# A change to a kernel

A Trainium2 kernel in raw Bass. Each change is traced through the code before it is run; then its result is given, and at the end why.

## The inputs

From the reference program:

~~~python
D_MODEL = 1024
BATCH = 1
SEQ = 256
DEPTH = 2
HEAD_DIM = 64
ROPE_THETA = 10000.0
EPS = 1e-6
Q_BLOCK = 128
A_HEADS = 4
MOBA_BLOCK = 256
MOBA_TOPK = 3
B_HEADS = 8
B_KV_HEADS = 2
WINDOW = 128
C_HEADS = 4
C_HALF = HEAD_DIM // 2
N_BRANCH = 3
D_FF = 2816
CONV_W = 3
A_W = A_HEADS * HEAD_DIM
B_QW = B_HEADS * HEAD_DIM
B_KVW = B_KV_HEADS * HEAD_DIM
C_W = C_HEADS * HEAD_DIM
IN_SIZES = (A_W, A_W, A_W, B_QW, B_KVW, B_KVW, C_W, C_W, C_W, N_BRANCH * D_MODEL)
IN_COLS = sum(IN_SIZES)
SPLIT_POINTS = tuple(np.cumsum(IN_SIZES)[:-1].tolist())
RWKV_HEADS = 8
RWKV_HEAD_DIM = 64
RWKV_WIDTH = RWKV_HEADS * RWKV_HEAD_DIM
DECAY_LORA = 64
AAA_LORA = 64
GATE_LORA = 128
RWKV_GN_EPS = 64e-5
RWKV_COLS = 3 * RWKV_WIDTH + DECAY_LORA + AAA_LORA + GATE_LORA
CONF_WIDTH = 256
CONF_CONV_WIDTH = 31
CONF_COLS = 2 * CONF_WIDTH
SHORT_WIDTH = 256
SHORT_CONV_WIDTH = 3
SHORT_COLS = 3 * SHORT_WIDTH
N_BRANCHES = 3
GATE_COLS = N_BRANCHES * D_MODEL
N_EXPERTS = 8
TOP_K = 2
def setup_inputs(seed=0):
    out = dict(first_inputs(seed))
    for name, value in second_inputs(seed + 1).items():
        if name != "x":
            out[name + "_2"] = value
    return out
def setup_inputs(seed=0):
    import zlib
    import numpy as np
    out = dict(_drawn_inputs(seed))
    spreads = {}
    factors = {'qn_a': 7.883,
     'kn_a': 8.0,
     'qn_b': 8.0,
     'kn_b': 8.0,
     'sinks': 7.046,
     'qn_c': 3.396,
     'kn_c': 3.256,
     'subln': 3.274,
     'conv_b': 4.725,
     'rwkv_w2_2': 8.0,
     'rwkv_a0_2': 5.546,
     'rwkv_k_k_2': 43.535,
     'rwkv_k_a_2': 7.489,
     'rwkv_ln_g_2': 30.483,
     'rwkv_ln_b_2': 29.517,
     'conf_dw_b_2': 5.206,
     'conf_ln_g_2': 21.696,
     'conf_ln_b_2': 23.408}
    for name, (base, spread) in spreads.items():
        noise = np.random.default_rng([zlib.crc32(name.encode()), seed]).standard_normal(out[name].shape)
        drawn = base * np.exp(spread * noise) if base else spread * noise
        out[name] = __import__('jax').numpy.asarray(drawn.astype(out[name].dtype))
    for name, factor in factors.items():
        out[name] = (out[name] * factor).astype(out[name].dtype)
    return out
~~~

## The kernel

This version passes the check below. Parts that the changes do not touch are left out, as marked.

~~~python
from contextlib import ExitStack
import numpy as np
import concourse.bass as bass
from concourse import mybir
F32 = mybir.dt.float32
F32R = mybir.dt.float32r
ALU = mybir.AluOpType
ACT = mybir.ActivationFunctionType
AX = mybir.AxisListType
P = 128
SEQ = 256
TB = SEQ // P
D = 1024
KT = D // P
DEPTH = 2
FF = 2816
FJ = FF // 256
N_EXP = 8
MORE = 3
# ... lines 20 to 24 left out
ALPHA = (2.0 * DEPTH) ** 0.25
# ... lines 26 to 38 left out
FFN_0 = MIX2_0 + MIX2
MIX2_1 = FFN_0 + FFN
MOE_0 = MIX2_1 + MIX2
N_UNITS = MOE_0 + N_EXP * FFN
# ... lines 43 to 49 stand in the diff
    for j in range(FJ):
        order += [("gate", j), ("up", j)]
        if j:
            order.append(("down", j - 1))
    return order + [("down", FJ - 1)]
def moe_order():
    order = []
    for j in range(FJ):
        order += [("near", j), ("far", j)]
# ... lines 59 to 61 left out
BRANCHES = {"b1": [(c, b) for c in range(4) for b in (0, 1)] + [(c, 2) for c in range(4)],
            "b2": [(c, b) for c in range(4) for b in (1, 2)] + [(c, 0) for c in range(4)]}
FFN_UNIT = {key: n for n, key in enumerate(ffn_order())}
class Rotation:
    def __init__(self, early, late, turnover):
        self.at = [i % early if i < turnover else (i - turnover) % late for i in range(FFN)]
        assert [self.at[i] for i in range(-late, 0)] == list(range(late))
        self.uses = [self.at.count(b) for b in range(early)]
    def nth(self, i):
# ... lines 71 to 87 left out
MOE_UNIT = {key: n for n, key in enumerate(moe_order())}
class Names:
    def __init__(self):
        self.at, self.size = {}, 0
    def add(self, name, width):
        self.at[name] = (self.size, width)
# ... lines 94 to 113 left out
CST = const_names()
class Steps:
    def __init__(self, sem, known, where):
        self.sem, self.known, self.where = sem, known, where
        self.now, self.steps, self.kind, self.start = 0, {}, "once", 0
    def done(self, *key):
        key = self._named(key)
        self.now += 1
        self.steps[key] = (self.kind, self.now - self.start)
        return self.sem, 1
# ... lines 124 to 132 left out
    def of(self, *key):
        last = self._named(key)
        key = last if last in self.steps or last in self.known else key
        return self.sem, self._value(*(self.steps.get(key) or self.known.get(key, ("once", 1))))
    def before(self, *key):
        return self.sem, self._value(*self.known.get(key, ("turn", 1)), lag=1)
    def last(self):
        return self.sem, self._value(self.kind, self.now - self.start)
    def same(self, key, as_key):
        self.steps[self._named(key)] = self.steps[self._named(as_key)]
    def enter(self):
        self.kind, self.start = "turn", self.now
        self.steps["base"] = self.now
    def again(self):
        self.steps["per"] = self.now - self.start
        self.now = self.start
    def leave(self):
        self.kind, self.start = "after", self.now
# ... lines 151 to 156 stand in the diff
            return ctx.enter_context(nc.sbuf_tensor(name, [P, -(-width // 8) * 8], F32))[:, 0:width]
        where = {"turn": None, "turns": None, "last": False}
        def steps(name):
            return Steps(ctx.enter_context(nc.semaphore(name)), known.get(name, {}), where)
# ... lines 161 to 163 left out
        cst = sb("cst", CST.size)
        norm_rows = sb("norm_rows", 2 * D)
# ... lines 166 to 169 left out
        gates = sb("gates", 24 * SEQ)
# ... lines 171 to 175 left out
        Z = sb("Z", 21504)
        z_at = nc.sbuf_base - 4 * 21504
        def rounded(name, at, width, base=None):
# ... lines 179 to 200 left out
        banks = [ctx.enter_context(nc.psum_tensor(f"bank{i}", [P, 512], F32))[:, :] for i in range(8)]
# ... lines 202 to 204 left out
        def ct(name, i=0, n=None):
            a, w = CST.at[name]
            return cst[:, a + i:a + (w if n is None else i + n)]
        small_at = {}
        def sm(name, width):
            if name not in small_at:
                used = sum(w for _, w in small_at.values())
                assert used + width <= 512
                small_at[name] = (used, width)
            a, w = small_at[name]
            return small[:, a:a + w]
        s_swapped = [ctx.enter_context(nc.semaphore(f"halves_swapped{b}")) for b in range(2)]
        T = steps("matmul_done")
# ... lines 218 to 223 stand in the diff
        s_x = [ctx.enter_context(nc.semaphore(f"x{tb}_loaded")) for tb in range(TB)]
        s_norm_rows = ctx.enter_context(nc.semaphore("norm_rows_loaded"))
        s_group_rows = ctx.enter_context(nc.semaphore("group_rows_loaded"))
        s_out = ctx.enter_context(nc.semaphore("out_stored"))
# ... lines 228 to 233 stand in the diff
        def home(h):
            return ring[:, h * UNIT:(h + 1) * UNIT] if h < RING else Z[:, 13312 + (h - RING) * UNIT:13312 + (h - RING + 1) * UNIT]
        def slot(u):
# ... lines 237 to 368 left out
        xr = xres.rearrange("p (b n) -> p b n", b=TB)
        xk = xT.rearrange("p (k n) -> p k n", k=KT)
        yk = yT.rearrange("p (k n) -> p k n", k=KT)
        gk = gates.rearrange("p (k n) -> p k n", k=24)
        hid = gates[:, 0:1024].rearrange("p (b c n) -> p b c n", b=2, c=2)
        act = gates[:, 1024:2048].rearrange("p (b n) -> p b n", b=2)
        cg = gates[:, 2048:3072].rearrange("p (b c n) -> p b c n", b=2, c=2)
        cv = gates[:, 3072:4096].rearrange("p (b c n) -> p b c n", b=2, c=2)
        act_m, hid_m = (gates[:, a:a + 512].rearrange("p (b n) -> p b n", b=2) for a in (0, 512))
        y_hi, y_lo = rounded("y_hi", 1024, D, gates_at), rounded("y_lo", 1024 + D, D, gates_at)
        pick = gates[:, 3072:3328].rearrange("p (b n) -> p b n", b=TB)
# ... lines 380 to 391 stand in the diff
        wa, pg = rkv[:, 12, :], rkv[:, 13, :]
        conf = Z[:, 3584:4608].rearrange("p (t n) -> p t n", n=SEQ)
        short = Z[:, 4608:6144].rearrange("p (t n) -> p t n", n=SEQ)
        a_ = Z[:, 6144:7168].rearrange("p (t n) -> p t n", n=SEQ)
        b_ = Z[:, 7168:8192].rearrange("p (t n) -> p t n", n=SEQ)
        tm = Z[:, 8192:11264].rearrange("p (x b n) -> p x b n", x=3, b=TB)
        rwo = Z[:, 11264:12288].rearrange("p (b n) -> p b n", b=TB)
        gram = Z[:, 12288:14336].rearrange("p (h n) -> p h n", h=8)
        invs = [x.rearrange("p (h n) -> p h n", h=8) for x in (Z[:, 16384:16896], v_.rearrange("p t n -> p (t n)")[:, 512:1024])]
# ... lines 401 to 423 left out
        def grow(v, shape, axis):
            return v.unsqueeze(axis).broadcast_to(shape)
        def load_turns(eng):
            eng.wait_ge(*V.of("turns"))
            where["turns"] = eng.value_load(turn_cells[0:1, 0:1], min_val=N_EXP - 1, max_val=N_EXP - 1 + MORE)
        @block.sync
        def _(sp):
            x_rows, out_rows = (d.rearrange("(b p) n -> p b n", p=P) for d in (x_d, out_d))
            sp.dma_start(xr[:, 0, :], x_rows[:, 0, :]).then_inc(s_x[0], 16)
# ... lines 433 to 436 left out
            sp.dma_start(xr[:, 1, :], x_rows[:, 1, :]).then_inc(s_x[1], 16)
            n_main = {1: LAYER1, 2: 2 * LAYER1, 3: FFN_0 + FFN, 4: MOE_0}[n_stages]
            ffn_starts = [l * LAYER1 + N_IN1 + N_PROJ + N_OUT for l in range(DEPTH)] + [FFN_0]
            def swap_halves(l, i):
                c, m = QK_PAIRS[i]
                sp.wait_ge(*pair_copied(l, i))
                if i >= 2:
                    sp.wait_ge(*G.of("roped", l, i - 2))
# ... lines 445 to 464 left out
            if n_stages == 4:
# ... lines 466 to 472 left out
                def turn(n, peeled, expert, next_expert):
                    where["turn"] = n
                    for i in range(2, FFN + 2):
                        user = MOE_SLOT.last_user(i)
                        if user >= 2:
                            sp.wait_ge(*V.of("moe_lo", user))
                        elif peeled:
                            sp.wait_ge(*(V.of("first_lo", user) if user >= 0 else first_free(i)))
                        else:
                            sp.wait_ge(*V.before("moe_lo", user % FFN))
                        if i < FFN:
                            load(i, expert)
                        else:
                            load(i - FFN, next_expert)
# ... lines 487 to 507 left out
        def _(pe):
# ... lines 509 to 571 left out
            def rows_split(j, n, key):
                last = j == FJ - 1
# ... lines 574 to 613 left out
            def project_out(l, blk, u0):
                at = 8 * BRANCHES[blk][0][1]
                steps = [(n, c, tb, half) for n in range(2) for c in range(2) for tb in range(TB) for half in range(2)]
# ... lines 617 to 992 left out
            if n_stages == 4:
# ... lines 994 to 999 left out
                mm(three[:, 2, :], ct("ones"), sel[:, 1, 0:8], start=False, stop=True).then_inc(*T.done("places"))
# ... lines 1001 to 1007 left out
                def scatter(tb, out):
                    for half in range(2):
                        for y in (y_hi, y_lo):
                            r = mm(out[half], pickT[:, tb * P:(tb + 1) * P], y[:, half * 512:(half + 1) * 512],
                                   start=(y is y_hi), stop=(y is y_lo))
                    return r
                def turn(n, peeled, last=False):
                    where["turn"] = n
                    def up(kind, j):
# ... lines 1017 to 1019 left out
                        else:
                            pe.wait_ge(*(V.of("first_lo", i) if peeled else V.before("moe_lo", i)))
# ... lines 1022 to 1026 left out
                        r.then_inc(*T.done("moe_unit", i))
                        T.same((f"moe_{kind}", j), ("moe_unit", i))
                    def turn_hidden(j):
                        pe.wait_ge(*V.of("moe_hidden", j))
                        if j:
                            pe.wait_ge(*V.of("hT", j - 1))
# ... lines 1033 to 1047 stand in the diff
                                    r = mm(banks[half], a[:, j % 2, c * P:(c + 1) * P],
                                           moe_part(b, i)[:, c * D + half * 512:c * D + (half + 1) * 512],
                                           start=(j == 0 and c == 0 and a is hT_hi and b is w_hi),
                                           stop=(j == FJ - 1 and c == 1 and b is w_lo))
                        r.then_inc(*T.done("moe_unit", i))
                        T.same(("moe_down", j), ("moe_unit", i))
                    for j in range(FJ):
                        if j == 0:
                            pe.wait_ge(*(V.of("xe0", 0) if peeled else V.before("xe", 0)))
                        elif j >= 2:
                            pe.wait_ge(*V.of("moe_hidden", j - 2))
                        up("near", j)
# ... lines 1060 to 1078 stand in the diff
                            r.then_inc(*T.done("pickT"))
                        if j == 4 and not last:
                            pe.wait_ge(*V.of("pick"))
                            for tb in range(TB):
                                r = mm(banks[7][:, 256:257], pick[:, tb, :], ct("token", tb, 1), start=(tb == 0), stop=(tb == TB - 1))
# ... lines 1084 to 1090 stand in the diff
                            if k % 4 == 3:
                                r.then_inc(*T.done("gather", k // 4))
                    turn_hidden(FJ - 1)
# ... lines 1094 to 1096 left out
                turn(0, True)
# ... lines 1098 to 1103 left out
                pe.wait_ge(*V.of("pickT"))
                pe.wait_ge(*V.of("last_y", 1))
                for tb in range(TB):
                    scatter(tb, banks[2 + 4 * tb:4 + 4 * tb]).then_inc(*T.done("last_scattered", tb))
        @block.scalar
        def _(sc):
# ... lines 1110 to 1117 left out
            def x_block_out(tb, k):
# ... lines 1119 to 1121 left out
                act_(xk[:, k:k + 2, at], src, ACT.Copy).then_inc(*A.done("x_block", tb, k))
            def x_hi_out(tag, l, tb, gain, dst=x_hi, ks=range(KT)):
                for k in ks:
# ... lines 1125 to 1128 left out
                    if gain:
                        act_(dst[:, k, at], src[:, k % 2, :], ACT.Copy, scale=pr(gain, k)).then_inc(*A.done("x_hi", tag, l, tb, k))
                    elif k % 2:
                        act_(dst[:, k - 1:k + 1, at], src, ACT.Copy).then_inc(*A.done("x_hi", tag, l, tb, k))
            def tokens_out(tag, l, u):
                sc.wait_ge(*T.of("unit", u))
                act_(first_tokens, banks[3], ACT.Copy).then_inc(*A.done("first_tokens", tag, l))
            def out_split(o0, n, free):
# ... lines 1137 to 1139 left out
                act_(out_hi[n], slot(o0 + n), ACT.Copy).then_inc(*A.done("hi", o0 + n))
            def sum_split(blk, l, n):
                sc.wait_ge(*V.of("merged", blk, l, 8 + n))
                at = 8 * BRANCHES[blk][0][1] + 2 * n
                act_(sum_hi[:, 2 * n:2 * n + 2, :], gk[:, at:at + 2, :], ACT.Copy).then_inc(*A.done("sum_hi", blk, l, n))
            def ffn_split(f0, n):
# ... lines 1146 to 1148 left out
                act_(part(w_hi, n), slot(f0 + n), ACT.Copy).then_inc(*A.done("hi", f0 + n))
# ... lines 1150 to 1159 left out
            def rms_sum(tag, l, tb, half, ready):
# ... lines 1161 to 1164 left out
                if half:
                    sc.wait_ge(*A.last())
# ... lines 1167 to 1338 left out
            def mixer(l, u0):
# ... lines 1340 to 1411 left out
                for p in range(TB):
# ... lines 1413 to 1432 left out
                    for cc in range(2):
# ... lines 1434 to 1436 left out
                        act_(xs[ch, :], banks[0][ch, :], ACT.Copy).then_inc(*A.done("xs", l, c))
                        fill(sum(CHUNK_FILL[:2]))
                        sc.wait_ge(*T.of("o", l, c))
                        act_(rwo[ch, p, :], banks[2][ch, :], ACT.Copy).then_inc(*A.done("o", l, c))
# ... lines 1441 to 1472 left out
            if n_stages == 4:
                mixer(1, MIX2_1)
                for i in range(2):
                    sc.wait_ge(*moe_loaded(i, 0))
                    act_(moe_part(w_hi, i), moe_slot(i), ACT.Copy).then_inc(*A.done("first_hi", i))
# ... lines 1478 to 1481 left out
                for i in range(2):
                    sc.wait_ge(*T.of("gather0", i))
                    act_(flat(xe_hi[:, 4 * i:4 * i + 4, :]), banks[2 + i], ACT.Copy).then_inc(*A.done("xe0", i))
                def y_high(half, key):
                    act_(y_hi[:, half * 512:(half + 1) * 512], banks[half], ACT.Copy, scale=sm("slot_weight", 1)).then_inc(*key)
                def turn(n, peeled, last=False):
                    where["turn"] = n
                    order = moe_order()
                    def hT(j):
                        sc.wait_ge(*T.of("turned_hidden", j))
                        if j >= 2:
                            sc.wait_ge(*T.of("moe_down", j - 2))
                        elif not peeled:
# ... lines 1495 to 1506 stand in the diff
                            sc.wait_ge(*(moe_loaded(i, n) if i < FFN else moe_loaded(i - FFN, n + 1)))
                            user = MOE_PART.last_user(i)
                            if user >= 0:
                                sc.wait_ge(*T.of("moe_unit", user))
                            elif not peeled:
                                sc.wait_ge(*T.before("moe_unit", user % FFN))
                            act_(moe_part(w_hi, at), moe_slot(at), ACT.Copy).then_inc(*A.done("moe_hi", at))
                        kind, j = order[i - 2]
                        if kind == "far":
                            sc.wait_ge(*T.of("moe_far", j))
                            if j >= 2:
                                sc.wait_ge(*V.of("moe_hidden", j - 2))
                            elif not peeled:
                                sc.wait_ge(*V.before("moe_hidden", FJ - 1))
# ... lines 1521 to 1529 stand in the diff
                            for x in range(0 if last else 2):
                                sc.wait_ge(*T.of("gather", x))
                                act_(flat(xe_hi[:, 4 * x:4 * x + 4, :]), banks[2 + x], ACT.Copy).then_inc(*A.done("xe", x))
                            hT(FJ - 1)
                A.enter()
                turn(0, True)
                A.again()
                load_turns(sc)
                with sc.Fori(1, where["turns"]) as n:
                    turn(n, False)
# ... lines 1540 to 1546 stand in the diff
                    layer_norm_sum("ln2", 1, tb)
        @block.vector
        def _(ve):
            where["last"] = False
            v = nc.vector
            def own():
                ve.wait_ge(*V.last())
# ... lines 1554 to 1619 left out
            def rms_apply(tag, l, tb):
                ve.wait_ge(*G.of("rstd", tag, l, tb))
# ... lines 1622 to 1654 left out
            def merge(blk, l, ns=range(12)):
                first = BRANCHES[blk][0][1]
# ... lines 1657 to 1925 left out
            def mixer(l, u0):
# ... lines 1927 to 1980 left out
                v.tensor_tensor(flat(a_), flat(kk), flat(t2), ALU.mult).then_inc(*V.done("at", l))
# ... lines 1982 to 2025 left out
                before = Filler(lambda n, q: None, lambda n: None)
# ... lines 2027 to 2178 left out
            if n_stages == 4:
# ... lines 2180 to 2188 left out
                sel, place, wgt = (every[:, 2 * i:2 * i + 2, :] for i in range(3))
# ... lines 2190 to 2195 left out
                v.tensor_reduce(sm("negtop", 2), lv, AX.X, ALU.max, negate=True).then_inc(*V.done("negtop"))
                fs, es = (grow(lv, [P, TB, 8, 8], axis) for axis in (2, 3))
                tie = grow(ct("tie").rearrange("p (e f) -> p e f", e=8), [P, TB, 8, 8], 1)
                v.tensor_tensor(eq_, fs, es, ALU.is_equal).then_inc(*V.done("eq"))
                v.tensor_tensor(gt_, fs, es, ALU.is_gt).then_inc(*V.done("gt"))
# ... lines 2201 to 2203 left out
                v.tensor_tensor(gt_, gt_, eq_, ALU.add).then_inc(*V.done("rank"))
                own()
                v.tensor_reduce(sm("rank", 16).rearrange("p (b e) -> p b e", b=TB), gt_, AX.X, ALU.add).then_inc(*V.done("rank"))
                own()
                rk = sm("rank", 16).rearrange("p (b e) -> p b e", b=TB)
                v.tensor_scalar(sel[:, :, 0:8], rk, 1.5, None, ALU.is_lt).then_inc(*V.done("selected"))
# ... lines 2210 to 2214 left out
                v.tensor_reduce(sm("wsum", 2), wv, AX.X, ALU.add).then_inc(*V.done("wsum"))
# ... lines 2216 to 2221 left out
                v.tensor_copy(place[:, :, 0:8], banks[1][:, 0:16].rearrange("p (b e) -> p b e", b=TB))\
                    .then_inc(*V.done("place"))
                v.tensor_scalar(sm("full", 8), banks[1][:, 16:24], P + 0.5, None, ALU.is_gt).then_inc(*V.done("full"))
                own()
                def one_hot(dst, n, times, key):
                    for tb in range(TB):
                        which = tables[:, 0:48] if times == "sel" else tables[:, 96:144]
                        at = bass.ds(n + 24 * tb, 1)
                        v.tensor_scalar(dst[:, tb, :], ct("slots"), tables[:, 48:96][:, at], which[:, at],
                                        ALU.is_equal, ALU.mult).then_inc(*V.done(key))
                ve.wait_ge(*V.of("place"))
# ... lines 2233 to 2239 left out
                v.tensor_tensor_scan(sm("nth", 8), ct("ones", 0, 8), sm("full", 8), 0.0, ALU.mult, ALU.add)\
                    .then_inc(*V.done("nth"))
                own()
                v.tensor_scalar(turn_cells[:, 0:1], sm("nth", 8)[0:1, 7:8], float(N_EXP - 1), None, ALU.add)\
                    .then_inc(*V.done("cells"))
                v.tensor_scalar(turn_cells[:, 1 + MORE:2 + MORE], sm("nth", 8)[0:1, 7:8], 0.0, None, ALU.mult)\
# ... lines 2246 to 2249 left out
                for q in range(MORE):
                    v.scalar_tensor_tensor(out=mine[:, q, :], in0=sm("nth", 8), scalar=q + 1.0, in1=sm("full", 8),
                                           op0=ALU.is_equal, op1=ALU.mult).then_inc(*V.done("mine"))
                own()
                v.tensor_tensor(which, mine, grow(ct("slots", 0, 8), [P, MORE, 8], 1), ALU.mult).then_inc(*V.done("which"))
# ... lines 2255 to 2258 left out
                v.tensor_reduce(sm("whom", MORE), which, AX.X, ALU.add).then_inc(*V.done("whom"))
# ... lines 2260 to 2263 left out
                v.tensor_copy(turn_cells[:, 1:1 + MORE], sm("whom", MORE)[0:1, :]).then_inc(*V.done("cells"))
                v.tensor_scalar(place[:, :, 8:8 + MORE], place[:, :, 8:8 + MORE], -float(P), None, ALU.add)\
                    .then_inc(*V.done("cells"))
                V.same(("turns",), ("cells",))
                xe_low("xe0", "xe0")
                def y_low(half, key):
# ... lines 2270 to 2299 stand in the diff
                                .then_inc(*V.done("moe_lo", at))
                        kind, j = order[i - 2]
                        if kind == "far":
# ... lines 2303 to 2305 left out
                            elif not peeled:
                                ve.wait_ge(*T.before("turned_hidden", FJ - 1))
                            v.tensor_tensor(hid_m[:, j % 2, :], act_m[:, j % 2, :], banks[4 + j % 2][:, 256:512], ALU.mult)\
# ... lines 2309 to 2319 stand in the diff
                                one_hot(pick, n + 1, "sel", "pick")
# ... lines 2321 to 2329 stand in the diff
                                xe_low("xe", "xe")
                            hT(FJ - 1)
                V.enter()
                turn(0, True)
                V.again()
                load_turns(ve)
                with ve.Fori(1, where["turns"]) as n:
                    turn(n, False)
# ... lines 2338 to 2344 stand in the diff
                    y_low(half, V.done("last_y", half))
                own()
                def add_last(tb, half, total):
                    d = xr[:, tb, half * 512:(half + 1) * 512]
# ... lines 2349 to 2351 left out
            V.steps[("final",)] = (V.kind, V.now - V.start)
        @block.gpsimd
        def _(po):
            where["last"] = False
            g = nc.gpsimd
            def own():
                po.wait_ge(*G.last())
# ... lines 2359 to 2361 left out
            def rms(tag, l):
                for tb in range(TB):
                    po.wait_ge(*V.of("rms", tag, l, tb))
                    power(sm("rstd", 2)[:, tb:tb + 1], sm("ms", 2)[:, tb:tb + 1], G.done("rstd", tag, l, tb))
            def block1(l):
                rms("b1", l)
                def roped(i):
# ... lines 2369 to 2371 left out
                    po.wait_ge(*halves_swapped(l, i))
                    g.tensor_tensor(halves(q), halves(q), grow(ct("cos" + dim), [P, m, SEQ], 1), ALU.mult).then_inc(*G.done("cosq", l, i))
                    own()
                    po.wait_ge(*V.of("rotsin", l, i))
                    g.tensor_tensor(q, q, rot[:, i % 2, 0:w], ALU.add).then_inc(*G.done("roped", l, i))
# ... lines 2377 to 2382 left out
            def ln(tag, l, key):
                for tb in range(TB):
                    po.wait_ge(*V.of("lnvar", tag, l, tb))
                    power(sm("rstd", 2)[:, tb:tb + 1], sm("ms", 2)[:, tb:tb + 1], G.done("lnrstd", tag, l, tb))
                po.wait_ge(*V.of(key, l, TB - 1))
# ... lines 2388 to 2391 left out
            def load_group_rows(l):
                g.dma_start(group_rows, rows_d[l, 4 * D:4 * D + 1024].partition_broadcast(P)).then_inc(s_group_rows, 16)
            def mixer(l, u0):
                def group_rstd(tb):
                    po.wait_ge(*V.of("gms", l, tb))
                    var = sm("gvar", 16)[:, 8 * tb:8 * tb + 8]
                    power(var, var, G.done("grstd", l, tb))
                def masked(p, lv, gg):
                    hs = slice(4 * gg, 4 * gg + 4)
                    g.tensor_tensor(off[:, hs, :], gram[:, hs, BA], grow(ct("levels", lv * 64, 64), [P, 4, 64], 1), ALU.mult)\
                        .then_inc(*G.done("off", l, p, lv, gg))
                if l == 0:
                    po.wait_ge(s_par, 32)
                    po.wait_ge(s_const, 32)
                po.wait_ge(*V.of("cum", l))
                g.tensor_tensor(flat(t2), flat(t1), flat(t0), ALU.subtract).then_inc(*G.done("cumex", l))
                for p in range(TB):
                    for gg in range(2):
                        hs = slice(4 * gg, 4 * gg + 4)
                        po.wait_ge(*V.of("first", l, p, gg))
                        po.wait_ge(*V.of("gram", l, p, 1, gg))
                        if p:
                            po.wait_ge(*T.of("o", l, 1))
                        else:
                            po.wait_ge(*V.of("bonus", l))
                            po.wait_ge(*V.of("ends", l))
                        ident4 = grow(ct("unit"), [P, 4, 64], 1)
                        g.tensor_tensor(tri[:, hs, :], tri[:, hs, :], ident4, ALU.add).then_inc(*G.done("tri1", l, p, gg))
                        masked(p, 0, gg)
                        inv = invs[0]
                        g.tensor_tensor(inv[:, hs, :], gram[:, hs, BA], grow(ct("near"), [P, 4, 64], 1), ALU.mult)\
                            .then_inc(*G.done("inv1", l, p, gg))
                        own()
                        g.tensor_tensor(inv[:, hs, :], inv[:, hs, :], ident4, ALU.add).then_inc(*G.done("first", l, p, gg))
                    for lv in range(5):
                        for gg in range(2):
                            if lv:
                                po.wait_ge(*T.of("lev", l, p, lv - 1, gg))
# ... lines 2430 to 2435 left out
            g.memset(mh, -0.5).then_inc(*G.done("minus_half"))
# ... lines 2437 to 2439 left out
            if n_stages >= 3:
                mixer(0, MIX2_0)
                po.wait_ge(*V.of("gb", 0))
                load_group_rows(1)
# ... lines 2444 to 2467 stand in the diff
    i, j = np.meshgrid(np.arange(P), np.arange(P), indexing="ij")
    c["ident"] = (i == j).astype(f)
    c["ones64"] = (i // 64 == j // 64).astype(f)
    c["ones32"] = (i // 32 == j // 32).astype(f)
    c["mean256"] = np.full((P, P), 1.0 / 256, f)
    for dim in (64, 32):
        half = dim // 2
        sign = np.where(np.arange(P) % 2 == 0, -1.0, 1.0).astype(f)[:, None]
# ... lines 2476 to 2520 left out
    at = [0]
# ... lines 2522 to 2593 left out
~~~

## The check

Each version is built for the chip and then run in the instruction-level simulator with its race detector on. The run must end, and the outputs must be finite and agree with the reference within bounds. A version can fail by a data race, a semaphore race, a deadlock, NaN or inf, wrong values, a read of memory that it has not written, or a refusal by the build. The simulator fills memory that was never written with NaN and refuses most reads of bytes that still belong to an earlier tile.

## Change 1, to the kernel above

~~~diff
--- before.py
+++ after.py
@@ -43,7 +43,6 @@
 RING = 4
 MOE_RING, MOE_RING_LATE, MOE_TURNOVER = 6, 5, 18
 MOE_SPLIT, MOE_SPLIT_LATE, MOE_SPLIT_TURNOVER = 4, 3, 24
-SCATTER = (3, 5)
 SPLIT = 3
 def ffn_order():
     order = []
@@ -151,6 +150,7 @@
         self.where["turn"], self.where["last"] = self.where["turns"], True
 def emit(nc, known, stream, par_d, cst_d, rows_d, x_d, out_d, n_stages):
     turn_rows_d = nc.dram_tensor("turn_rows", (SEQ, D), F32).ap()
+    slot_rows_d = nc.dram_tensor("slot_rows", (N_EXP - 1 + MORE + 1, P, D), F32).ap()
     ctx = ExitStack()
     with ctx:
         def sb(name, width):
@@ -218,6 +218,7 @@
         A = steps("scalar_done")
         V = steps("vector_done")
         G = steps("pool_done")
+        L = steps("last_turn_rows_found")
         s_head = ctx.enter_context(nc.semaphore("head_loaded"))
         s_const = ctx.enter_context(nc.semaphore("const_loaded"))
         s_par = ctx.enter_context(nc.semaphore("par_loaded"))
@@ -228,6 +229,9 @@
         s_rows_kept = ctx.enter_context(nc.semaphore("rows_kept"))
         s_rows_asked = ctx.enter_context(nc.semaphore("rows_asked"))
         s_gathered = ctx.enter_context(nc.semaphore("rows_gathered"))
+        s_slots_filled = ctx.enter_context(nc.semaphore("slot_rows_filled"))
+        s_slots_kept = ctx.enter_context(nc.semaphore("slot_rows_kept"))
+        s_slots_back = [ctx.enter_context(nc.semaphore(f"slot_rows_back{tb}")) for tb in range(TB)]
         s_slot = [ctx.enter_context(nc.semaphore(f"slot{i}_loaded")) for i in range(RING + 2)]
         s_moe_slot = [ctx.enter_context(nc.semaphore(f"moe_slot{i}_loaded")) for i in range(MOE_RING)]
         block = ctx.enter_context(nc.Block())
@@ -380,12 +384,19 @@
         pickw = gates[:, 3328:3584].rearrange("p (b n) -> p b n", b=TB)
         pickT = rounded("pickT", 3584, TB * P, gates_at)
         pickw_sum = gates[:, 3840:4096]
-        moe_acc = gates[:, 4096:6144].rearrange("p (b n) -> p b n", b=TB)
+        y_rows = gates[:, 4096:4096 + D]
+        slot_tables = {"slot_row": (0, 16), "slot_over": (16, 16), "slot_hot": (32, 16), "slot_first": (48, 8), "slot_more": (56, 8),
+                       "slot_end": (64, 1), "slot_kept": (72, 2 * TB), "slot_at": (80, 2 * TB), "slot_share": (88, 2 * TB)}
+        def slot_table(name):
+            a, w = slot_tables[name]
+            return gates[:, 3072 + a:3072 + a + w]
+        slot_rows = [[gates[:, 5120:5120 + D], Z[:, 12288:12288 + D]], [gates[:, a:a + D] for a in (1024, 1024 + D)]]
         xe_hi, xe_lo = (rounded(n, a, KT * P).rearrange("p (k n) -> p k n", k=KT)
                         for n, a in (("xe_hi", 13440), ("xe_lo", 14464)))
         hT_hi, hT_lo = (rounded(n, a, 512).rearrange("p (b n) -> p b n", b=2) for n, a in (("hT_hi", 15488), ("hT_lo", 16000)))
         turn_rows = Z[:, 12288:12288 + D]
-        row_at = ctx.enter_context(nc.sbuf_tensor("row_at", [P, 8], mybir.dt.uint32))[:, 0:1]
+        row_at_and_back = ctx.enter_context(nc.sbuf_tensor("row_at", [P, 8], mybir.dt.uint32))
+        row_at, rows_back_at = row_at_and_back[:, 0:1], row_at_and_back[:, 1:1 + 2 * TB]
         turn_cells = ctx.enter_context(nc.sbuf_tensor("turn_cells", [1, 2 + MORE], mybir.dt.int32))[:, :]
         rkv = Z[:, 0:3584].rearrange("p (t n) -> p t n", n=SEQ)
         r_, k_, v_ = rkv[:, 0:4, :], rkv[:, 4:8, :], rkv[:, 8:12, :]
@@ -1033,15 +1044,13 @@
                         for c in range(2):
                             r = nc.tensor.transpose(banks[6][:, c * P:(c + 1) * P], hid_m[:, j % 2, c * P:(c + 1) * P],
                                                     ct("ident"))
-                            if c == 0 and peeled and j in SCATTER:
-                                r.then_inc(*T.done("scattered", SCATTER.index(j)))
                         r.then_inc(*T.done("turned_hidden", j))
                     def down(j):
                         i = MOE_UNIT[("down", j)]
                         pe.wait_ge(*V.of("moe_lo", i))
                         pe.wait_ge(*V.of("hT", j))
                         if j == 0:
-                            pe.wait_ge(*V.of("y", 1))
+                            pe.wait_ge(*A.of("y", 1))
                         for c in range(2):
                             for half in range(2):
                                 for a, b in ((hT_hi, w_hi), (hT_lo, w_hi), (hT_hi, w_lo)):
@@ -1060,19 +1069,11 @@
                         if j == 0:
                             pe.wait_ge(*(V.of("xe0", 1) if peeled else V.before("xe", 1)))
                         up("far", j)
-                        if j - 1 in SCATTER and not peeled:
-                            tb = SCATTER.index(j - 1)
-                            pe.wait_ge(*(V.of("acc", 0) if tb else V.before("pickT")))
-                            if tb == 0:
-                                pe.wait_ge(*V.of("y", 1))
-                            scatter(tb, banks[2:4]).then_inc(*T.done("scattered", tb))
                         if j:
                             turn_hidden(j - 1)
                         if j >= 2:
                             down(j - 2)
-                        if j == 8:
-                            if not last:
-                                pe.wait_ge(*V.of("row_at"))
+                        if j == 8 and last:
                             pe.wait_ge(*V.of("pickw"))
                             for tb in range(TB):
                                 r = nc.tensor.transpose(banks[7][:, tb * P:(tb + 1) * P], pickw[:, tb, :], ct("ident"))
@@ -1084,7 +1085,6 @@
                             r.then_inc(*T.done("row_at"))
                     if not last:
                         pe.wait_ge(s_gathered, n * 16 + 16)
-                        pe.wait_ge(*V.of("acc", 1))
                         for k in range(KT):
                             r = nc.tensor.transpose(banks[2 + k // 4][:, (k % 4) * P:(k % 4 + 1) * P],
                                                     turn_rows[:, k * P:(k + 1) * P], ct("ident"))
@@ -1495,12 +1495,12 @@
                             sc.wait_ge(*T.before("moe_down", FJ - 1))
                         act_(hT_hi[:, j % 2, :], banks[6][:, 0:256], ACT.Copy).then_inc(*A.done("hT", j))
                     for half in range(2):
+                        at = slice(half * 512, (half + 1) * 512)
                         if peeled:
-                            act_(y_hi[:, half:half + 1], ct("ones", 0, 1), ACT.Copy).then_inc(*A.done("y", half))
+                            act_(y_rows[:, half:half + 1], ct("ones", 0, 1), ACT.Copy).then_inc(*A.done("y", half))
                         else:
-                            sc.wait_ge(*T.before("scattered", 1))
                             sc.wait_ge(*T.before("moe_down", FJ - 1))
-                            y_high(half, A.done("y", half))
+                            act_(y_rows[:, at], banks[half], ACT.Copy).then_inc(*A.done("y", half))
                     for i in range(2, FFN + 2):
                         at = i % FFN
                         if i < FFN or not last:
@@ -1521,9 +1521,8 @@
                             act_(act_m[:, j % 2, :], banks[4 + j % 2][:, 0:256], ACT.Silu).then_inc(*A.done("moe_silu", j))
                             if j:
                                 hT(j - 1)
-                            if j == 9:
+                            if j == 9 and last:
                                 sc.wait_ge(*T.of("pickT"))
-                                sc.wait_ge(*V.of("y", 1))
                                 act_(pickw_sum, banks[7][:, 0:256], ACT.Copy, accum_out=sm("slot_weight", 1))\
                                     .then_inc(*A.done("slot_weight"))
                         if (kind, j) == ("down", FJ - 3):
@@ -1540,7 +1539,7 @@
                 A.leave()
                 turn(where["turns"], False, True)
                 sc.wait_ge(*T.of("moe_down", FJ - 1))
-                sc.wait_ge(*T.of("scattered", 1))
+                sc.wait_ge(*V.of("res2", 1, 1))
                 for half in range(2):
                     y_high(half, A.done("last_y", half))
                 for tb in range(TB):
@@ -2270,30 +2269,58 @@
                     at = slice(half * 512, (half + 1) * 512)
                     v.scalar_tensor_tensor(out=y_lo[:, at], in0=banks[half], scalar=sm("slot_weight", 1),
                                            in1=y_hi[:, at].bitcast(F32), op0=ALU.mult, op1=ALU.subtract).then_inc(*key)
+                def find_slot_rows():
+                    row, over, hot = (slot_table(n).rearrange("p (b e) -> p b e", b=TB) for n in ("slot_row", "slot_over", "slot_hot"))
+                    rank = sm("rank", 16).rearrange("p (b e) -> p b e", b=TB)
+                    experts = ct("slots", 0, 8)
+                    v.tensor_scalar(slot_table("slot_first"), experts, float(P), None, ALU.mult).then_inc(*L.done("slot_first"))
+                    v.tensor_scalar(slot_table("slot_more"), experts, -float(P), float(P * (N_EXP - 2)), ALU.mult, ALU.add)\
+                        .then_inc(*L.done("slot_more"))
+                    v.tensor_scalar(over, place[:, :, 0:8], P - 0.5, None, ALU.is_gt).then_inc(*L.done("slot_over"))
+                    v.tensor_scalar(slot_table("slot_end"), sm("nth", 8)[:, 7:8], float(P), P * (N_EXP - 1) - 0.5, ALU.mult, ALU.add)\
+                        .then_inc(*L.done("slot_end"))
+                    ve.wait_ge(*L.last())
+                    v.scalar_tensor_tensor(out=slot_table("slot_more"), in0=sm("nth", 8), scalar=float(P), in1=slot_table("slot_more"),
+                                           op0=ALU.mult, op1=ALU.add).then_inc(*L.done("slot_more"))
+                    v.tensor_tensor(row, place[:, :, 0:8], grow(slot_table("slot_first"), [P, TB, 8], 1), ALU.add).then_inc(*L.done("slot_row"))
+                    ve.wait_ge(*L.last())
+                    v.tensor_tensor(over, over, grow(slot_table("slot_more"), [P, TB, 8], 1), ALU.mult).then_inc(*L.done("slot_over"))
+                    ve.wait_ge(*L.last())
+                    v.tensor_tensor(row, row, over, ALU.add).then_inc(*L.done("slot_row"))
+                    ve.wait_ge(*L.last())
+                    for k in range(2):
+                        for name, of in (("slot_at", row), ("slot_share", wgt[:, :, 0:8])):
+                            v.scalar_tensor_tensor(out=hot, in0=rank, scalar=float(k), in1=of, op0=ALU.is_equal, op1=ALU.mult)\
+                                .then_inc(*L.done("slot_hot"))
+                            ve.wait_ge(*L.last())
+                            v.tensor_reduce(slot_table(name)[:, TB * k:TB * k + TB], hot, AX.X, ALU.add).then_inc(*L.done(name))
+                            ve.wait_ge(*L.last())
+                    v.tensor_scalar(slot_table("slot_kept"), slot_table("slot_at"), slot_table("slot_end"), None, ALU.is_lt)\
+                        .then_inc(*L.done("slot_kept"))
+                    ve.wait_ge(*L.last())
+                    v.tensor_tensor(slot_table("slot_share"), slot_table("slot_share"), slot_table("slot_kept"), ALU.mult)\
+                        .then_inc(*L.done("slot_share"))
+                    v.tensor_tensor(rows_back_at, slot_table("slot_at"), slot_table("slot_kept"), ALU.mult)\
+                        .then_inc(*L.done("rows_back_at"))
+                def add_slot_rows(tb):
+                    first, second = slot_rows[tb]
+                    share = slot_table("slot_share")
+                    ve.wait_ge(s_slots_back[tb], 32)
+                    ve.wait_ge(*L.of("rows_back_at"))
+                    v.tensor_scalar(first, first, share[:, tb:tb + 1], None, ALU.mult).then_inc(*V.done("slots_scaled", tb))
+                    own()
+                    v.scalar_tensor_tensor(out=first, in0=second, scalar=share[:, TB + tb:TB + tb + 1], in1=first,
+                                           op0=ALU.mult, op1=ALU.add).then_inc(*V.done("slots_added", tb))
+                    own()
                 def turn(n, peeled, last=False):
                     where["turn"] = n
                     order = moe_order()
-                    def accumulate(tb):
-                        ve.wait_ge(*T.of("scattered", tb))
-                        for half in range(2):
-                            d = moe_acc[:, tb, half * 512:(half + 1) * 512]
-                            if peeled:
-                                v.memset(d, 0.0).then_inc(*V.done("acc", tb))
-                            else:
-                                v.tensor_tensor(d, d, banks[2 + half], ALU.add).then_inc(*V.done("acc", tb))
                     def hT(j):
                         ve.wait_ge(*A.of("hT", j))
                         v.tensor_tensor(hT_lo[:, j % 2, :], banks[6][:, 0:256], hT_hi[:, j % 2, :].bitcast(F32), ALU.subtract)\
                             .then_inc(*V.done("hT", j))
                     for i in range(2, FFN + 2):
                         at = i % FFN
-                        if i == 4:
-                            for half in range(2):
-                                ve.wait_ge(*A.of("y", half))
-                                if peeled:
-                                    v.tensor_copy(y_lo[:, half:half + 1], ct("ones", 0, 1)).then_inc(*V.done("y", half))
-                                else:
-                                    y_low(half, V.done("y", half))
                         if i < FFN or not last:
                             ve.wait_ge(*A.of("moe_hi", at))
                             v.tensor_tensor(moe_part(w_lo, at), moe_slot(at), moe_part(w_hi, at).bitcast(F32), ALU.subtract)\
@@ -2309,11 +2336,9 @@
                                 .then_inc(*V.done("moe_hidden", j))
                         if kind == "far" and j:
                             hT(j - 1)
-                            if j - 1 in SCATTER:
-                                accumulate(SCATTER.index(j - 1))
-                            if j == 7:
-                                if not peeled:
-                                    ve.wait_ge(*T.before("pickT"))
+                            if j == 1 and last:
+                                find_slot_rows()
+                            if j == 7 and last:
                                 one_hot(pickw, n, "wgt", "pickw")
                             if j == 2 and not last:
                                 ve.wait_ge(*(T.of("gather0", 1) if peeled else T.before("gather", 1)))
@@ -2321,9 +2346,8 @@
                             if j == 5 and not last:
                                 ve.wait_ge(*T.of("row_at"))
                                 v.tensor_copy(row_at, banks[7][:, 256:257]).then_inc(*V.done("row_at"))
-                            if j == 9:
+                            if j == 9 and last:
                                 ve.wait_ge(*A.of("slot_weight"))
-                                ve.wait_ge(*T.of("scattered", 1))
                                 v.tensor_scalar(pickT, banks[7][:, 0:256], 0.0, None, ALU.is_gt).then_inc(*V.done("pickT"))
                         if (kind, j) == ("down", FJ - 3):
                             if not last:
@@ -2338,7 +2362,8 @@
                 V.leave()
                 turn(where["turns"], False, True)
                 for tb in range(TB):
-                    v.scalar_tensor_tensor(out=xr[:, tb, :], in0=xr[:, tb, :], scalar=ALPHA, in1=moe_acc[:, tb, :],
+                    add_slot_rows(tb)
+                    v.scalar_tensor_tensor(out=xr[:, tb, :], in0=xr[:, tb, :], scalar=ALPHA, in1=slot_rows[tb][0],
                                            op0=ALU.mult, op1=ALU.add).then_inc(*V.done("res2", 1, tb))
                 for half in range(2):
                     ve.wait_ge(*A.of("last_y", half))
@@ -2444,24 +2469,45 @@
                 ln("ln2", 0, "x2")
             if n_stages == 4:
                 load_norm_rows(1, 0)
+                for q in range(1 + MORE):
+                    g.dma_start(slot_rows_d[N_EXP - 1 + q], cst[:, 0:D]).then_inc(s_slots_filled, 16)
                 mixer(1, MIX2_1)
                 for tb in range(TB):
                     g.dma_start(turn_rows_d[tb * P:(tb + 1) * P, :], xr[:, tb, :]).then_inc(s_rows_kept, 16)
                 po.wait_ge(s_rows_kept, 16 * TB)
-                def turn(n):
-                    where["turn"] = n
+                po.wait_ge(s_slots_filled, 16 * (1 + MORE))
+                def keep_slot_rows(n):
+                    po.wait_ge(*A.of("y", 1))
+                    g.dma_start(slot_rows_d[n - 1], y_rows).then_inc(s_slots_kept, 16)
+                def gather_turn(n):
                     po.wait_ge(*V.of("row_at"))
                     g.sem_inc(s_rows_asked, 1)
                     g.indirect_dma_start(turn_rows, None, turn_rows_d, bass.IndirectOffsetOnAxis(ap=row_at, axis=0))\
                         .then_inc(s_gathered, 16)
-                turn(0)
+                where["turn"] = 0
+                gather_turn(0)
                 load_turns(po)
                 with po.Fori(1, where["turns"]) as n:
-                    turn(n)
+                    where["turn"] = n
+                    keep_slot_rows(n)
+                    po.wait_ge(s_slots_kept, n * 16)
+                    gather_turn(n)
                 where["turn"], where["last"] = where["turns"], True
+                keep_slot_rows(where["turns"])
+                po.wait_ge(s_slots_kept, where["turns"] * 16)
+                po.wait_ge(*L.of("rows_back_at"))
+                po.wait_ge(*T.before("gather", 1))
+                po.wait_ge(*T.of("moe_unit", MOE_UNIT[("far", 7)]))
+                g.sem_inc(s_rows_asked, 1)
+                slots_d = slot_rows_d.rearrange("t p n -> (t p) n")
+                for tb in range(TB):
+                    for k in range(2):
+                        at = rows_back_at[:, TB * k + tb:TB * k + tb + 1]
+                        g.indirect_dma_start(slot_rows[tb][k], None, slots_d, bass.IndirectOffsetOnAxis(ap=at, axis=0))\
+                            .then_inc(s_slots_back[tb], 16)
                 ln("ln2", 1, "x2")
             G.steps[("final",)] = (G.kind, G.now - G.start)
-    return {"matmul_done": T.steps, "scalar_done": A.steps, "vector_done": V.steps, "pool_done": G.steps}
+    return {"matmul_done": T.steps, "scalar_done": A.steps, "vector_done": V.steps, "pool_done": G.steps, "last_turn_rows_found": L.steps}
 def constants():
     f = np.float32
     c = {}
~~~

### Trace

1. Hunks in the diff's order.
- `SCATTER` is dropped.
- `slot_rows_d` (11 x 128 x 1024, DRAM) is added.
- Step counter `L` and semaphores `s_slots_filled`, `s_slots_kept`, `s_slots_back[2]` are added.
- `moe_acc` (gates 4096:6144) becomes `y_rows` (4096:5120). The slot tables sit at gates 3072:3164. The `slot_rows` are gates 5120:6144, Z 12288:13312, gates 1024:2048 and 2048:3072. `rows_back_at` takes columns 1:5 of the `row_at` tensor.
- PE: the per-turn scatter goes, `down(0)` waits on `A.of("y", 1)`, the `pickw` transposes run only in the last turn, and the `acc` wait before the gather goes.
- ACT: copies banks 0 and 1 to `y_rows`; `slot_weight` only in the last turn; `last_y` waits on `res2`.
- DVE: `find_slot_rows`, `add_slot_rows`; accumulation and per-turn `y_low` go.
- Pool: fills, keeps and gathers slot rows. The result dictionary gains `L.steps`.

2. Row arithmetic. Experts use turns 0..7 and overflow turns follow. `slot_first` is 128e. `slot_more` is -128e + 768 + 128·nth. For place 130 with nth 1 the row is 130 + 128e - 128e + 768 + 128 = 1026, which is turn 8, slot 2. That matches the first extra turn and the passing `place - 128`. `slot_end` is 128·total + 895.5 and `turns` is 7 + total, so exactly the rows of turns before the last are kept. Others get index 0 and share 0, and the last turn reaches `xr` through `scatter`. No token is counted twice.

3. Layout of the tables. `rank` 0 and 1 select the two experts through `is_equal`. `tensor_reduce` writes columns `TB*k:TB*k+TB`; the Pool reads `TB*k+tb`, and `add_slot_rows` uses `tb` and `TB+tb`. The order agrees. Widths 16, 16, 16, 8, 8, 1, 4, 4, 4 do not overlap. Every dependent DVE operation has an `L.last()` wait before it; the final pair both read `slot_kept` after one. The Trainium skill's VectorE page says a same-engine read needs such a wait, and it is there. The uint32 result is from integral values below 2^24.

4. Do the slot tables overwrite a live `pick` (3072:3328)? The last `pick` is read by PE's `row_at` matmul of the turn before, and DVE then does `ve.wait_ge(*T.of("row_at"))`. `find_slot_rows` runs one turn later, and the last turn makes no `pick`. Closed.

5. `y_rows` across turns. ACT in turn 2 overwrites what the Pool's DMA of turn 1 reads. ACT waits `T.before("moe_down", FJ - 1)`. In turn 1 PE does `pe.wait_ge(s_gathered, 32)` before that down unit, and the Pool issued that gather only after `po.wait_ge(s_slots_kept, n * 16)`, i.e. 16. The DMA read is therefore finished. In a middle turn, n = 5, the fifth keep brings the count to 80 = 5·16. The last keep brings it to turns·16. Only one keep is in flight at a time, so increments cannot be confused.

6. First trip: the peeled ACT writes only columns 0 and 1 of `y_rows`; is partial data stored? The first `keep_slot_rows` has n = 1 and waits for turn 1's `y`, when both halves are full copies. Index n - 1 runs 0..9 at most, inside 11. Whether any router scratch lies at gates 4096 during the peeled write depends on lines 2180-2263, partly left out; the printed lines do not place it there.

7. DRAM contents. Rows of turns 0..6 are always written, since `turns` is at least 7. Slots 7..10 are filled by four DMAs, and `po.wait_ge(s_slots_fill`​`ed, 16 * (1 + MORE))` is 64. Their source `cst` is loaded: the Pool waited `s_const` at 32 in `mixer(0, ...)`. Slot 7 can only be rewritten in turn 8, after that wait. Closed.

8. PSUM banks 0 and 1: `down(0)` starts a new group after `A.of("y", 1)`. ACT is a strict FIFO, and this is the second copy's increment. ACT itself waited for the previous turn's last down. The old DVE reader is gone. Closed.

9. Banks 2 and 3 with the `acc` wait gone. Their readers are `xe_hi` on ACT and `xe_low` on DVE. PE waits `V.before("xe", 1)` (or `xe0` 1) at `j == 0`, before the next gather transposes. DVE's subtraction needs ACT's result. Closed.

10. Bank 7. `pe.wait_ge(*V.of("row_at"))` was removed before the transposes. These now run only in the last turn and wait on `V.of("pickw")`, which DVE issues after the previous turn's `row_at` copy; DVE is FIFO. Between turns PE waits on the new `pick`, also later than that copy. Closed.

11. Final gather destinations. Z 12288 was read by the last gather transposes: `po.wait_ge(*T.before("gather", 1))` covers it. Gates 5120 has no remaining user, and gates 1024:3072 has none in turns before `last_y`. Offsets are ready through `L.of("rows_back_at")`, and stores through `s_slots_kept`. Each `s_slots_back[tb]` gets two DMAs and is waited at 32, the full count, so both have landed.

12. Does `y_hi` (1024:2048) overwrite `slot_rows[1][0]` too early? ACT waits `V.of("res2", 1, 1)`, after both scaled reads; `slots_added` is followed by `own()`, so 2048:3072 is consumed too. `y_lo` follows ACT's `last_y`. Closed.

13. Could these waits form a cycle? ACT waits DVE's `res2`; DVE waits the Pool's rows; the Pool waits `L` at `j == 1`, PE's far unit 7 and earlier gathers. None of those needs `last_y`. PE's final scatter waits on `last_y` only after all its units. No cycle.

14. `slot_weight` on ACT: the removed `V.of("y", 1)` wait leaves `y_high` reading ACT's own accumulator. DVE waits `A.of("slot_weight")` at `j == 9`, and `res2` follows, which ACT waits on. Ordered by the chain.

15. Names and legality. `L` never enters a loop, so its counts are plain; `where["last"]` is true at both the record in DVE and the waits in DVE and Pool. The Pool touches no PSUM. `slot_rows_d[n - 1]` indexes DRAM by a loop value; how the builder takes a bare expression there is not shown. The extra `s_rows_asked` increment comes after all earlier ones, and it only raises the count.

16. Weighing: no access is found unordered, and the arithmetic agrees. The riskiest new access is the reuse of `y_rows` each turn, closed by `po.wait_ge(s_slots_kept, n * 16)` ahead of the gather that PE waits for. The remaining doubt is in left-out scratch placements and the dynamic index. The forecast is a pass.

Verdict before the run: it passes the check (chance of passing: 79 in 100).

### Result

The version passed the check. It also gave the right result on a Trainium2 chip.

## Why change 1 passed

A near version read memory that it had not written, or went out of bounds:

~~~text
RuntimeError: Attempt to read data for sbuf tensor gates (id: 13) accessed memory that's potentially conflicting with
  - y_hi_70 (line 179, 
~~~

From that version to this one:

~~~diff
--- before.py
+++ after.py
@@ -1540,5 +1540,5 @@
                 turn(where["turns"], False, True)
                 sc.wait_ge(*T.of("moe_down", FJ - 1))
-                sc.wait_ge(*V.of("slots_added", 1))
+                sc.wait_ge(*V.of("res2", 1, 1))
                 for half in range(2):
                     y_high(half, A.done("last_y", half))
~~~

The easiest place to break is the reuse of gates columns 1024 to 2047. `slot_rows[1][0]` is `gates[:, a:a + D]` with `a` = 1024, and `rounded("y_hi", 1024, D, gates_at)` is a second name for the same bytes.

For `tb` = 1, DVE scales that row, adds the second row into it (`slots_added`), then reads it once more in the `res2` instruction, as `in1=slot_rows[tb][0]`. ACT's `y_high` then writes `y_hi` over it. `sc.wait_ge(*V.of("res2", 1, 1))` holds ACT until that last reader has finished.

The near version waited on `V.of("slots_added", 1)`. That increment comes before the `res2` read, so ACT could write while DVE still had to read. Its message names a read of `gates` that conflicts with `y_hi_70`; the printed part of the message does not name the reader, but the `res2` instruction for `tb` = 1 is the only read of these columns between the two increments. The one differing line removes that conflict.

The second row, columns 2048 to 3071, is shared with `y_lo`. Its reader is the `slots_added` instruction, and `y_low` runs later on DVE, behind `own()` and `A.of("last_y", half)`.

The rule comes from the code and the message: where another engine later writes an overlaid buffer, that write must be ordered after every read of the buffer, to the last.

The trace in hindsight. The verdict held, but step 12 closed the central risk for an incomplete reason. It says ACT waits "after both scaled reads", which is true. The near version's wait on `slots_added` also comes after both of those reads, and it failed. The deciding read is `in1=slot_rows[tb][0]` in `res2` itself, which the step does not name. Step 16 ranked `y_rows` as the riskiest access instead.



The pass settles the doubt of step 15 about `slot_rows_d[n - 1]`: the build takes it. Step 6 (router scratch) rested on left-out lines; the run showed no fault there.

To carry over. When gathered rows are laid over a buffer that another engine later writes, list every read of each row to the last, including the instruction that consumes the result, and check that the writer waits for that one.
